# A change to a kernel

A Trainium2 kernel in Tile for eight cores. Each change is traced through the code before it is run; then its result is given, and at the end why.

## The inputs

From the reference program:

~~~python
D_MODEL = 1024
BATCH = 1
SEQ = 2048
DEPTH = 1
GRID_W = 64
CTX_LEN = 256
N_MIXERS = 3
N_ATTN_LAYERS = len(range(0, DEPTH, N_MIXERS))
N_LRU_LAYERS = len(range(1, DEPTH, N_MIXERS))
N_CONV_LAYERS = len(range(2, DEPTH, N_MIXERS))
HEAD_DIM = 64
N_HEADS = D_MODEL // HEAD_DIM
N_KV_HEADS = 4
GROUP = N_HEADS // N_KV_HEADS
WINDOW = 128
BLOCK = 128
ROPE_BASE = 10000.0
D_RNN = D_MODEL
LRU_BLOCK_W = 256
N_LRU_BLOCKS = D_RNN // LRU_BLOCK_W
LRU_CONV_W = 4
LRU_CONV_PAD = (LRU_CONV_W // 2, LRU_CONV_W - 1 - LRU_CONV_W // 2)
LRU_C = 8.0
CONV_K = 31
CONV_PAD = (CONV_K // 2, CONV_K // 2)
N_EXPERTS = 16
D_FF_EXPERT = 2 * D_MODEL
EC_CAPACITY_FACTOR = 2
DEEPNORM_ALPHA = (2 * DEPTH) ** 0.25
DEEPNORM_BETA = (8 * DEPTH) ** -0.25
LN_EPS = 1e-5
NEG_INF = -1e30
kernel_name = "hybrid_interleaved_diffusion_trunk"
~~~

The reference program's inputs, by name, type and shape, before any split over the cores:

~~~text
x: bfloat16 [1, 2048, 1024]
c: bfloat16 [1, 1024]
ctx: bfloat16 [1, 256, 1024]
c_ctx: bfloat16 [1024]
ada_w: bfloat16 [1, 1024, 6144]
ada_b: bfloat16 [1, 6144]
ln1_g: bfloat16 [1, 1024]
ln1_b: bfloat16 [1, 1024]
ln2_g: bfloat16 [1, 1024]
ln2_b: bfloat16 [1, 1024]
attn_w_qkv: bfloat16 [1, 1024, 1536]
attn_sink: bfloat16 [1, 16]
attn_w_o: bfloat16 [1, 1024, 1024]
lru_w_in: bfloat16 [0, 1024, 2048]
lru_conv_w: bfloat16 [0, 4, 1024]
lru_conv_b: bfloat16 [0, 1024]
lru_gate_a_w: bfloat16 [0, 2, 4, 256, 256]
lru_gate_a_b: bfloat16 [0, 2, 1024]
lru_gate_x_w: bfloat16 [0, 2, 4, 256, 256]
lru_gate_x_b: bfloat16 [0, 2, 1024]
lru_lambda: bfloat16 [0, 2, 1024]
lru_w_out: bfloat16 [0, 1024, 1024]
conv_w_in: bfloat16 [0, 1024, 2048]
conv_b_in: bfloat16 [0, 2048]
conv_dw_w: bfloat16 [0, 31, 1024]
conv_dw_b: bfloat16 [0, 1024]
conv_ln_g: bfloat16 [0, 1024]
conv_ln_b: bfloat16 [0, 1024]
conv_w_out: bfloat16 [0, 1024, 1024]
conv_b_out: bfloat16 [0, 1024]
moe_router: bfloat16 [1, 1024, 16]
moe_w1: bfloat16 [1, 16, 1024, 2048]
moe_w3: bfloat16 [1, 16, 1024, 2048]
moe_w2: bfloat16 [1, 16, 2048, 1024]
~~~

## The kernel

This version passes the check below. Parts that the changes do not touch are left out, as marked.

~~~python
import contextlib
import numpy as np
import concourse.bass as bass
from concourse import mybir
from concourse.replica_groups import get_cc_xor_peer_info
BF = mybir.dt.bfloat16
F32 = mybir.dt.float32
U32 = mybir.dt.uint32
I32 = mybir.dt.int32
ALU = mybir.AluOpType
ACT = mybir.ActivationFunctionType
AX = mybir.AxisListType
ET = mybir.EngineType
ALL = [list(range(8))]
MESH = ("core_a", "core_b", "hbm")
ALPHA = 2.0 ** 0.25
EPS = 1e-5
CAP = 256
NREF = 4
WD = 1024
PIECES = [(0, 320), (320, 640), (640, 896), (896, 1024)]
FIN, SLOT = 2, 3
def input_shard_spec():
    return {
        "moe_w1": (None, MESH, None, None),
        "moe_w3": (None, MESH, None, None),
        "moe_w2": (None, MESH, None, None),
    }
def _bf(a):
    import ml_dtypes
    return np.ascontiguousarray(a.astype(ml_dtypes.bfloat16))
def _rope_table():
    n = np.arange(2048)
    inv = 10000.0 ** (-np.arange(16, dtype=np.float64) / 16)
    ang = np.concatenate([(n // 64)[:, None] * inv, (n % 64)[:, None] * inv], axis=-1)
    c, s = np.cos(ang), np.sin(ang)
    return np.concatenate([c, c, -s, s], axis=-1).astype(np.float32)
def _mask_table():
    m = np.zeros((16, 128, 640), np.float32)
    q = np.arange(128)[:, None]
    k = np.arange(128)[None, :]
    for b in range(16):
        m[b, :, 256:384] = np.where((k >= q) & (b > 0), 0, -1e30)
        m[b, :, 512:640] = np.where((k <= q) & (b < 15), 0, -1e30)
    return _bf(m.reshape(2048, 640))
def _row_table():
    r, p = np.arange(8)[:, None], np.arange(256)[None, :]
    return (p // 128 * 1024 + r * 128 + p % 128).astype(np.float32)
# ... lines 49 to 62 left out
def _consts_f32():
    p = np.arange(128)
    j = p % 64
    thr0 = np.where(j == 0, 0.0, 2.0 ** (j - 64.0))
    sel2 = np.stack([p == 0, p == 64], axis=1)
    mask2 = np.stack([p < 64, p >= 64], axis=1)
    wid = np.broadcast_to(64.0 ** -(np.arange(NREF) + 1), (128, NREF))
    return np.ascontiguousarray(
        np.concatenate([np.ones((128, 128)), sel2, j[:, None] / 64.0, thr0[:, None], mask2, wid], axis=1).astype(np.float32)
    )
def kernel(tc, ins, outs):
    nc = tc.nc
    out = outs[0]
    V, S, G, PE = nc.vector, nc.scalar, nc.gpsimd, nc.tensor
# ... lines 77 to 88 left out
    def after(later, earlier):
        tc.add_manual_dep(
            later.ins, earlier.ins.name,
            mybir.DependencyInfo(mybir.DependencyClass.Sync, mybir.DependencyReason.DATA), reason="after",
        )
    def order(later, earlier):
        tc.add_manual_dep(
            later.ins, earlier.ins.name,
            mybir.DependencyInfo(mybir.DependencyClass.NoSync, mybir.DependencyReason.DATA), reason="order",
        )
    with (
        tc.tile_pool(name="keep", bufs=1) as keep,
        tc.tile_pool(name="wts", bufs=6) as wpool,
        tc.tile_pool(name="dr", bufs=1, space=bass.MemoryType.DRAM) as dram,
    ):
        cb = keep.tile([128, 960], BF, name="cb")
        cf = keep.tile([128, 134 + NREF], F32, name="cf")
        ident, ones, tri, iota, blk = (cb[:, i * 128:(i + 1) * 128] for i in range(5))
        e6 = cb[0:6, 640:768]
        agd = dram.tile([2048, 1024], BF, name="agd")
        dense = [dram.tile([2048, b_ - a_], BF, name="dense%d" % i) for i, (a_, b_) in enumerate(PIECES)]
        rows_d = dram.tile([8, 512], F32, name="rows_d")
        vcd = dram.tile([256, 260], BF, name="vcd")
        rr1 = keep.tile([128, 2, 1024], F32, name="rr1")
        mvk = keep.tile([128, 2, 2], F32, name="mvk")
        rsk = keep.tile([128, 2], F32, name="rsk")
        g2r = keep.tile([128, 1024], F32, name="g2r")
        l1g = keep.tile([128, 1024], BF, name="l1g")
        l1b = keep.tile([128, 1024], BF, name="l1b")
        l2g = keep.tile([128, 1024], BF, name="l2g")
        l2b = keep.tile([128, 1024], BF, name="l2b")
        x2 = keep.tile([128, 2, 1024], BF, name="x2")
        aff = keep.tile([128, 8, 2, 2], F32, name="aff")
        a48 = keep.tile([128, 2, 16, 3], BF, name="a48")
        ares = keep.tile([128, 2, 2, 16], F32, name="ares")
        hb = keep.tile([48, 2, 128], BF, name="hb")
        rt = keep.tile([128, 8, 16], BF, name="rt")
        zt = keep.tile([128, 512], BF, name="zt")
        vals = keep.tile([128, 16, 2], F32, name="vals")
        hv = keep.tile([6, 8, 256], BF, name="hv")
        pw = keep.tile([128, 1], F32, name="pw")
        A2 = keep.tile([128, 1024], F32, name="A2")
        B2 = keep.tile([128, 1024], F32, name="B2")
        t2s = [keep.tile([128, 512], F32, name="t2%d" % i) for i in range(2)]
        nmr = keep.tile([128, 1], F32, name="nmr")
        myrow = keep.tile([128, 256], F32, name="myrow")
        idxf = keep.tile([128, 2], F32, name="idxf")
        def load_expert(e):
            lst, dm = {}, []
            for c in range(4):
                for nm in ("moe_w1", "moe_w3"):
                    t = wpool.tile([128, 8, 512], BF, name="wt", tag="wt")
# ... lines 141 to 144 left out
            for c in range(4):
                t = wpool.tile([128, 4, 1024], BF, name="wt", tag="wt")
# ... lines 147 to 151 left out
        with (
            tc.tile_pool(name="att", bufs=1) as at,
            tc.tile_pool(name="attw", bufs=2) as aw,
            tc.tile_pool(name="attw3", bufs=4) as aw3,
            tc.tile_pool(name="psS", bufs=2, space=bass.MemoryType.PSUM) as psS,
            tc.tile_pool(name="psP", bufs=2, space=bass.MemoryType.PSUM) as psP,
            tc.tile_pool(name="psO", bufs=2, space=bass.MemoryType.PSUM) as psO,
            contextlib.ExitStack() as es_,
            contextlib.ExitStack() as xs_,
        ):
            ea = es_.enter_context(tc.tile_pool(name="early", bufs=1))
            ew = es_.enter_context(tc.tile_pool(name="earlyw", bufs=2))
            crow = ea.tile([18, 128], BF, name="crow")
# ... lines 165 to 167 left out
            adaw1 = ea.tile([128, 8, 2, 128], BF, name="adaw1")
            nc.sync.dma_start(out=crow[16:18, :], in_=ins["ada_b"][0:1, bass.ds(pid * 256, 256)].rearrange("o (m f) -> (o m) f", m=2))
            nc.sync.dma_start(out=adaw1[:].rearrange("p k m f -> p k (m f)"), in_=ins["ada_w"][0][:, bass.ds(pid * 256, 256)].rearrange("(k p) f -> p k f", p=128))
            xt = at.tile([128, 2, 1024], BF, name="xt")
            xc = ea.tile([32, 1024], BF, name="xc")
            nc.sync.dma_start(out=xt[:], in_=x[bass.ds(off_own, 256), :].rearrange("(a p) d -> p a d", p=128))
            nc.sync.dma_start(out=xc[:], in_=ctx[bass.ds(pid * 32, 32), :])
            wqt = [wpool.tile([128, 8, 512], BF, name="wt", tag="wt") for _ in range(3)]
# ... lines 176 to 178 left out
            def warm(rhs, n, pool=psP, tag="pt", behind=None):
                wps = pool.tile([128, 512], F32, name="wps", tag=tag)
                for i in range(n):
                    w_i = PE.matmul(wps[:, 0:rhs.shape[-1]], zt[:, 0:128], rhs, start=True, stop=True)
                    if i == 0 and behind is not None:
                        order(w_i, behind)
            warm(zt[:], 6)
            G.memset(pw[:], -0.5)
            qz = at.tile([128, 2, 16, 128], BF, name="qz")
            G.memset(qz[:], 0.0)
            vO = at.tile([128, 2, 4, 65], BF, name="vO")
            vcx = ea.tile([32, 4, 65], BF, name="vcx")
            G.memset(vO[:, :, :, 64:65], 1.0)
            G.memset(vcx[:, :, 64:65], 1.0)
            modA = keep.tile([128, 2, 8, 2], F32, name="modA")
            cps = psO.tile([128, 18], BF, name="cps", tag="op")
            PE.transpose(cps[:], crow[:], ident[0:18, 0:18])
            ccol = ea.tile([128, 18], F32, name="ccol")
            V.tensor_copy(ccol[:], cps[:])
            th = ea.tile([128, 16], F32, name="th")
            S.activation(th[:], ccol[:, 0:16], ACT.Tanh, scale=0.5)
            V.tensor_scalar(th[:], th[:], 0.5, 0.5, op0=ALU.mult, op1=ALU.add)
            scol = ea.tile([128, 2, 8], BF, name="scol")
            V.tensor_mul(scol[:].rearrange("p c k -> p (c k)"), th[:], ccol[:, 0:16])
            warm(adaw1[:, 0:2].rearrange("p k m f -> p (k m f)"), 3)
            mps = psO.tile([128, 2, 2], F32, name="mps", tag="op")
# ... lines 205 to 207 left out
            mym = ea.tile([128, 2, 2], F32, name="mym")
            mym_i = V.tensor_tensor(mym[:], mps[:], ccol[:, 16:18].unsqueeze(2).to_broadcast([128, 2, 2]), op=ALU.add)
            tps = []
            for kk in range(2):
                tp = psP.tile([128, 4, 256], BF, name="tp", tag="pt")
# ... lines 213 to 216 left out
            tpc = psO.tile([128, 8, 32], BF, name="tpc", tag="op")
# ... lines 218 to 225 left out
            rope = ea.tile([128, 2, 128], F32, name="rope")
# ... lines 227 to 230 left out
            mask = at.tile([128, 2, 640], BF, name="mask")
            nc.sync.dma_start(out=mask[:], in_=d_mask[bass.ds(off_own, 256), :].rearrange("(a p) d -> p a d", p=128))
            brow = ea.tile([4, 128], BF, name="brow")
            orow = ea.tile([4, 128], BF, name="orow")
            bof = ea.tile([4, 128], F32, name="bof")
# ... lines 236 to 238 left out
            idf = ea.tile([128, 128], F32, name="idf")
            G.tensor_copy(idf[:], ident)
            sinkb = at.tile([128, 16], BF, name="sinkb")
            nc.sync.dma_start(out=sinkb[:], in_=ins["attn_sink"][0:1, :].to_broadcast([128, 16]))
            uT = ea.tile([128, 8, 256], BF, name="uT")
            uC = ea.tile([128, 8, 32], BF, name="uC")
            for kk in range(2):
                tp = tps[kk]
                for k in range(4):
                    K_ = kk * 4 + k
# ... lines 249 to 252 left out
            ucm = ea.tile([128, 8, 32], F32, name="ucm")
            V.tensor_tensor(ucm[:], tpc[:], modA[:, 1, :, 1:2].to_broadcast([128, 8, 32]), op=ALU.mult)
            V.tensor_tensor(uC[:], ucm[:], modA[:, 0, :, 1:2].to_broadcast([128, 8, 32]), op=ALU.add)
            kO = at.tile([128, 2, 2, 128], BF, name="kO")
            kH = at.tile([128, 2, 2, 128], BF, name="kH")
            vH = at.tile([128, 2, 4, 65], BF, name="vH")
            kC = at.tile([128, 8, 2, 32], BF, name="kC")
            vC = at.tile([128, 2, 260], BF, name="vC")
            kcx = ea.tile([128, 2, 32], BF, name="kcx")
            def rope_mul(ps3, cosb, s1, s2, nsh, eng=V, bufs=None):
                if bufs is None:
                    ta = ew.tile([128, *nsh, 64], F32, name="ropa", tag="ropa")
                    tb = ew.tile([128, *nsh, 64], F32, name="ropb", tag="ropb")
                else:
                    ta, tb = bufs
                eng.tensor_tensor(ta[:], ps3, cosb, op=ALU.mult)
                eng.tensor_tensor(tb[..., 0:32], ps3[..., 32:64], s1, op=ALU.mult)
                eng.tensor_tensor(tb[..., 32:64], ps3[..., 0:32], s2, op=ALU.mult)
                return ta, tb
            kv = psS.tile([128, 2, 2, 256], F32, name="kv", tag="sp")
            kr = ea.tile([128, 2, 4, 64], BF, name="kr")
            for w in range(2):
# ... lines 275 to 277 left out
                if w == 0:
# ... lines 279 to 286 left out
                    kcp = psO.tile([128, 2, 32], F32, name="kcp", tag="op")
# ... lines 288 to 292 left out
            vcp = psO.tile([32, 256], F32, name="vcp", tag="op")
# ... lines 294 to 296 left out
            kp = psP.tile([128, 2, 2, 128], BF, name="kp", tag="pt")
# ... lines 298 to 317 left out
            adaw2 = wpool.tile([128, 8, 512], BF, name="wt", tag="wt")
            after(nc.sync.dma_start(out=adaw2[:], in_=ins["ada_w"][0][:, bass.ds(pid * 512 + 2048, 512)].rearrange("(k p) f -> p k f", p=128)), kO_i)
            wo = at.tile([128, 8, 1024], BF, name="wo")
            v16 = at.tile([16, 128], BF, name="v16")
# ... lines 322 to 330 left out
            for i_ in sm_i:
                order(i_, vc_i)
            def load_wo(k0, k1, behind):
                i_ = nc.sync.dma_start(out=wo[:, k0:k1], in_=ins["attn_w_o"][0].rearrange("(k p) f -> p k f", p=128)[:, k0:k1])
                after(i_, behind)
                order(i_, sm_i[-1])
            qps, qrs = {}, {}
            def qmm(b, h, pool, tag):
                qp = qps[b, h] = pool.tile([128, 512], F32, name="qp", tag=tag)
                for k in range(8):
                    order(PE.matmul(qp[:], uT[:, k, b * 128:b * 128 + 128], wqt[h][:, k, :], start=k == 0, stop=k == 7), kv_last)
            def qrope(b, h):
                E = G if b else V
# ... lines 344 to 350 left out
                qr = ew.tile([128, 4, 2, 64], BF, name="qr", tag="qr")
# ... lines 352 to 361 left out
            def spare(sp):
                return sp[:, 0:256].bitcast(BF).rearrange("p (k t) -> p k t", k=4)
            def qturn(b, h, sp=None):
                qr = qrs[b, h]
                tq = psP.tile([128, 4, 128], BF, name="tq", tag="pt") if sp is None else spare(sp)
                for i in range(4):
                    PE.transpose(tq[:, i, :], qr[:, i].rearrange("p s d -> p (s d)"), ident)
                c_i = V.tensor_copy(qz[0:64, b, h * 8:h * 8 + 4, :], tq[0:64])
                if (b, h) == (0, 1):
                    load_wo(0, 4, c_i)
                S.copy(qz[64:128, b, h * 8 + 4:h * 8 + 8, :], tq[64:128])
# ... lines 373 to 380 left out
            nsink = at.tile([128, 16], F32, name="nsink")
            G.tensor_scalar(nsink[:], sinkb[:], -1.0, None, op0=ALU.mult)
            g1r = at.tile([128, 1024], F32, name="g1r")
            nms = [aw.tile([128, 16], F32, name="nm", tag="nm") for _ in range(2)]
            obs = [aw.tile([128, 16, 64], BF, name="ob", tag="ob") for _ in range(2)]
            oTs = [aw.tile([128, 8, 128], BF, name="oT", tag="oT") for _ in range(2)]
            ops = {}
            def head(b, h):
                g, hh, gp = h // 4, h % 4, h // 8
                if hh == 0 or (b, h) == (1, 14):
                    ops[b, g] = psO.tile([128, 4, 65], F32, name="op", tag="op")
# ... lines 392 to 394 left out
                sp = psS.tile([128, 1024], F32, name="sp", tag="sp")
# ... lines 396 to 401 left out
                sm = aw3.tile([128, 640], F32, name="sm", tag="sm")
# ... lines 403 to 406 left out
                p = aw3.tile([128, 640], BF, name="p", tag="p")
                S.activation(p[:], sm[:], ACT.Exp, bias=nms[b][:, h:h + 1], scale=-1.0)
                pt = psP.tile([128, 5, 128], BF, name="pt", tag="pt")
                for j in range(5):
                    PE.transpose(pt[:, j, :], p[:, j * 128:(j + 1) * 128], ident)
                pT = aw3.tile([128, 5, 128], BF, name="pT", tag="pT")
# ... lines 413 to 421 left out
            def finish(b, g, i0=0, i1=4):
                op, hs = ops[b, g], slice(g * 4 + i0, g * 4 + i1)
                o0, o1 = (0, 2) if i0 else (i0, i1)
                es = aw.tile([128, 4], F32, name="es", tag="es")
                ev = es[:, 0:i1 - i0]
                V.tensor_tensor(ev, nms[b][:, hs], nsink[:, hs], op=ALU.subtract)
                S.activation(ev, ev, ACT.Exp)
                V.tensor_tensor(ev, ev, op[:, o0:o1, 64], op=ALU.add)
                V.reciprocal(ev, ev)
                V.tensor_tensor(obs[b][:, hs, :], op[:, o0:o1, 0:64], ev.unsqueeze(2).to_broadcast([128, i1 - i0, 64]), op=ALU.mult)
            def turn(b, g, sp=None, j0=0, j1=2):
                if sp is None:
                    tq = psP.tile([128, 2, 128], BF, name="tq", tag="pt")[:]
                else:
                    tq = sp[:, 896:1024].bitcast(BF).rearrange("p (k t) -> p k t", k=2)
                for j in range(j0, j1):
                    PE.transpose(tq[:, j, :], obs[b][:, g * 4 + 2 * j:g * 4 + 2 * j + 2, :].rearrange("p a d -> p (a d)"), ident)
                S.copy(oTs[b][:, g * 2 + j0:g * 2 + j1, :], tq[:, j0:j1])
            sts = [aw.tile([128, 4, 6], F32, name="st", tag="st") for _ in range(2)]
            HALF = (slice(0, 512), slice(512, 1024))
            def proj(b, sl, yp, k0, k1):
                for k in range(k0, k1):
                    PE.matmul(yp, oTs[b][:, k, :], wo[:, k, sl], start=k == 0, stop=k == 7)
            def resid(b, i, sl, yp):
                V.scalar_tensor_tensor(rr1[:, b, sl], xt[:, b, sl], ALPHA, yp, op0=ALU.mult, op1=ALU.add)
                V.bn_stats(sts[b][:, i, :], rr1[:, b, sl])
            def stats(b):
                mv, rstd = mvk[:, b, :], rsk[:, b:b + 1]
                V.bn_aggr(mv, sts[b][:, 0:4 - 2 * b].rearrange("p a b -> p (a b)"))
                ve = aw.tile([128, 1], F32, name="ve", tag="ve")
                V.tensor_scalar(ve[:], mv[:, 1:2], EPS, None, op0=ALU.add)
                G.tensor_tensor(rstd, ve[:], pw[:], op=ALU.pow)
            def norm(b, n):
                sl, mv, rstd = HALF[n], mvk[:, b, :], rsk[:, b:b + 1]
                t2 = t2s[n]
                if b == 0 or n == 1:
                    if n == b:
                        V.scalar_tensor_tensor(nmr[:], mv[:, 0:1], -1.0, rstd, op0=ALU.mult, op1=ALU.mult)
                    G.tensor_scalar(t2[:], rr1[:, b, sl], rstd, nmr[:], op0=ALU.mult, op1=ALU.add)
                    G.tensor_tensor(t2[:], t2[:], A2[:, sl], op=ALU.mult)
                    G.tensor_tensor(x2[:, b, sl], t2[:], B2[:, sl], op=ALU.add)
                else:
                    order(V.scalar_tensor_tensor(t2[:], rr1[:, b, sl], mv[:, 0:1], A2[:, sl], op0=ALU.subtract, op1=ALU.mult), hb_i[0])
                    V.scalar_tensor_tensor(x2[:, b, sl], t2[:], rstd, B2[:, sl], op0=ALU.mult, op1=ALU.add)
            rhs_ = [aw.tile([128, 1024], BF, name="rh", tag="rh") for _ in range(2)]
            rTs = [aw.tile([128, 8, 128], BF, name="rT", tag="rT") for _ in range(2)]
            def route_cast(b, n):
                if b == 0:
                    G.tensor_copy(rhs_[b][:, HALF[n]], rr1[:, b, HALF[n]])
                elif n == 0:
                    S.copy(rhs_[b][:, HALF[n]], rr1[:, b, HALF[n]])
                else:
                    G.tensor_copy(rhs_[b][:, 512:768], rr1[:, b, 512:768])
                    S.copy(rhs_[b][:, 768:1024], rr1[:, b, 768:1024])
            def route(b, n, lp, sp=None):
                xp = spare(sp) if sp is not None else (psO if n else psP).tile([128, 4, 128], BF, name="xp", tag="op" if n else "pt")
                for k in range(4):
                    PE.transpose(xp[:, k, :], rhs_[b][:, n * 512 + k * 128:n * 512 + (k + 1) * 128], ident)
                S.copy(rTs[b][:, n * 4:n * 4 + 4, :], xp[:, :, :])
                if lp is not None:
                    logits(b, n * 4, n * 4 + 4, lp)
            def logits(b, k0, k1, lp):
                for k in range(k0, k1):
                    for i in range(2):
                        l_i = PE.matmul(lp, rTs[b][:, k, :], rr2[:, k, i, 0, :], start=k + i == 0, stop=k + i == 8)
                return l_i
            def route_fin(b, lp):
                lu = aw.tile([128, 16], F32, name="lu", tag="lu")
                V.scalar_tensor_tensor(lu[:], c1n[:], mvk[:, b, 0:1], lp, op0=ALU.mult, op1=ALU.add)
                V.scalar_tensor_tensor(lu[:], lu[:], rsk[:, b:b + 1], c0[:], op0=ALU.mult, op1=ALU.add)
                lm = aw.tile([128, 1], F32, name="lm", tag="lm")
                V.tensor_reduce(lm[:], lu[:], AX.X, ALU.max, negate=True)
                ls = aw.tile([128, 1], F32, name="ls", tag="ls")
                ex = aw.tile([128, 16], F32, name="ex", tag="ex")
# ... lines 496 to 502 left out
            def route_out(b):
                hp_ = psP.tile([48, 128], BF, name="hp_", tag="pt")
                t_i = PE.transpose(hp_[:], a48[:, b].rearrange("p e c -> p (e c)"), ident)
                hb_i[0] = V.tensor_copy(hb[:, b, :], hp_[:])
                return t_i
            hb_i = [None]
            def route0(sp):
                lp = sp[:, 0:16]
                logits(0, 0, 8, lp)
                return lp
            def proj0(n):
                sl = slice(n * 256, n * 256 + 256)
                yp = psP.tile([128, 256], F32, name="yp", tag="pt")
                proj(0, sl, yp[:], 0, 8)
                resid(0, n, sl, yp[:])
            wA = {}
            rr2 = at.tile([128, 8, 2, 2, 16], BF, name="rr2")
            c1n = at.tile([128, 16], F32, name="c1n")
            c0 = at.tile([128, 16], F32, name="c0")
            v32 = at.tile([16, 128], F32, name="v32")
            def router_cols(sp):
                vT = sp[:, 0:8].bitcast(BF)
                PE.transpose(vT, v16[:], ident[0:16, 0:16])
                ct = at.tile([128, 4, 8], F32, name="ct")
# ... lines 527 to 533 left out
                ra = at.tile([128, 8, 2, 16], F32, name="ra")
# ... lines 535 to 538 left out
            def router_consts(sp):
                cp = sp[:, 0:64]
                for k in range(8):
                    PE.matmul(cp, ones, rr2[:, k].rearrange("p h a e -> p (h a e)"), start=k == 0, stop=k == 7)
                cs = at.tile([128, 64], F32, name="cs")
                V.tensor_copy(cs[:], cp)
                V.scalar_tensor_tensor(c1n[:], cs[:, 0:16], -1.0, cs[:, 32:48], op0=ALU.mult, op1=ALU.subtract)
                V.tensor_tensor(c0[:], cs[:, 16:32], cs[:, 48:64], op=ALU.add)
            def late_rows(q_i):
                rp = psO.tile([128, 4], F32, name="rp", tag="op")
# ... lines 549 to 551 left out
                rc = ea.tile([128, 4], F32, name="rc")
                V.tensor_copy(rc[:], rp[:])
                rq = psO.tile([4, 128], F32, name="rq", tag="op")
                PE.matmul(rq[:], rc[:], idf[:], start=True, stop=True)
                mrow = ea.tile([4, 128], F32, name="mrow")
# ... lines 557 to 574 left out
                for i, (a_, b_) in enumerate(PIECES):
                    dv = dense[i][:].rearrange("(n p) w -> p n w", p=128)
                    for n in range(0, 16, 4):
                        z_ = nc.sync.dma_start(out=dv[:, n:n + 4, :], in_=zt[:, 0:b_ - a_].unsqueeze(1).to_broadcast([128, 4, b_ - a_]))
                        order(z_, wa_i[4])
                order(wa_i[5], z_)
            lp0 = []
            later = {
# ... lines 583 to 590 left out
            for b in range(2):
                for h in range(16):
                    sp = head(b, h)
                    if h % 4 in (1, 3) and (b, h) not in ((0, 1), (0, 3)):
                        bg = (b, h // 4 - 1) if h > 3 else (0, 3)
                        finish(*bg) if h % 4 == 1 else turn(*bg, sp)
                    if (b, h) in later:
                        later[b, h](sp)
            cc = xs_.enter_context(tc.collective(replica_groups=ALL, shared_outs=[vals[:], hv[:], agd[:]], sems=4))
            cc.remote_dma_broadcast_einops(agd[0:1024, :], x2[:, 0, :], remote_sem=cc.sems[2], repeat="R p d -> S (R p) d")
            ypb = [psS.tile([128, 512], F32, name="ypb", tag="sp") for _ in range(2)]
            for n in range(2):
# ... lines 603 to 617 left out
            lp1 = psO.tile([128, 16], F32, name="lp", tag="op")[:]
# ... lines 619 to 621 left out
            l_i = logits(1, 0, 8, lp1)
            warm(xt[:, 0, 0:512], 6, behind=l_i)
            stats(1)
            route_fin(1, lp1)
            warm(xt[:, 0, 0:512], 3, behind=route_out(1))
            vv = vals[:].rearrange("p (r a) e -> p r (a e)", r=8)
            cc.remote_dma_broadcast_einops(hv[:], hb[:].rearrange("q b t -> q (b t)"), remote_sem=cc.sems[0], rearrange="R (S q) t -> S q R t")
            cc.remote_dma_broadcast_einops(vv, aff[:].rearrange("p s a e -> p s (a e)"), remote_sem=cc.sems[1], rearrange="R p S f -> S p R f")
            norm(1, 0)
            norm(1, 1)
            cc.remote_dma_broadcast_einops(agd[1024:2048, :], x2[:, 1, :], remote_sem=cc.sems[3], repeat="R p d -> S (R p) d")
            cc.wait_inc(cc.sems[0], 16, acquire=[hv[:]])
            cc.wait_inc(cc.sems[1], 16, acquire=[vals[:]])
            cc.wait_inc(cc.sems[2], 16, acquire=[agd[0:1024]])
            cc.wait_inc(cc.sems[3], 16, acquire=[agd[1024:2048]])
            xs_.close()
        with tc.tile_pool(name="srch", bufs=2) as sw, tc.tile_pool(name="moe", bufs=1) as mo, tc.tile_pool(name="moew", bufs=2) as mw:
            wB, _ = load_expert(1)
            idx = mo.tile([128, 2, 2], U32, name="idx")
            gate = mo.tile([128, 2, 2], F32, name="gate")
            onesf, sel2, jdiv, thr0, step = cf[:, 0:128], cf[:, 128:130], cf[:, 130:131], cf[:, 131:132], cb[:, 832:960]
            with tc.tile_pool(name="psV", bufs=1, space=bass.MemoryType.PSUM) as psV, tc.tile_pool(
                name="psT", bufs=1, space=bass.MemoryType.PSUM
            ) as psT, tc.tile_pool(name="srch2", bufs=1) as so:
                jd = so.tile([128, WD], BF, name="jd")
                ja = so.tile([128, 2048 - WD], BF, name="ja")
                V.memset(jd[:, 0:1], 0.0)
                S.activation(ja[:, 0:1], pw[:], ACT.Sign)
                vbd = psV.tile([128, 1024], F32, name="vbd")
                vba = psV.tile([128, 1024], F32, name="vba")
                run = so.tile([128, 32], F32, name="run")
                G.memset(run[:], 1.0)
                G.memset(run[:, 16:17], 0.0)
                iox = so.tile([128, 128, 16], BF, name="iox")
# ... lines 656 to 659 left out
                NA = 2048 - WD
                def count(thr, ind):
                    cd = sw.tile([128, 1], F32, name="cd", tag="cd")
                    ca = sw.tile([128, 1], F32, name="ca", tag="ca")
                    tb = thr
                    if isinstance(thr, list):
                        tb = sw.tile([128, 1], F32, name="tb", tag="tb")
                        S.copy(tb[:], thr[1][:])
                        thr, tb = thr[0][:], tb[:]
                    V.tensor_scalar(jd[:], vbd[:], thr, -(CAP - 0.75 - NA / 2.0), op0=ALU.is_ge, op1=ALU.add, accum_out=cd[:])
                    S.activation(ja[:], vba[:], ACT.Sign, bias=tb, scale=-1.0, accum_out=ca[:])
                    V.scalar_tensor_tensor(ind, ca[:], 0.5, cd[:], op0=ALU.mult, op1=ALU.is_le)
                ind = sw.tile([128, 1], BF, name="ind", tag="ind")
                count(thr0, ind[:])
                n = psT.tile([128, 1], F32, name="n", tag="pp")
                PE.matmul(n[:], blk, ind[:], start=True, stop=True)
                lbits = mo.tile([128, 1], I32, name="lbits")
                lof = lbits[:].bitcast(F32)
                cj = mo.tile([128, 1], F32, name="cj")
                thr = [psT.tile([128, 1], F32, name="thr%d" % i, tag="thr%d" % i) for i in range(2)]
                V.tensor_scalar(lbits[:], n[:], 62.0, 8388608.0, op0=ALU.add, op1=ALU.mult)
                V.scalar_tensor_tensor(cj[:], n[:], 1.5, jdiv, op0=ALU.is_ge, op1=ALU.add)
                t0 = mo.tile([128, 1], F32, name="t0")
                V.tensor_tensor(t0[:], cj[:], lof, op=ALU.mult)
                t0b = mo.tile([128, 1], BF, name="t0b")
                wk = mo.tile([128, NREF], F32, name="wk")
                wkb = mo.tile([128, NREF], BF, name="wkb")
                blkw = mo.tile([128, NREF - 1, 128], BF, name="blkw")
                mw2 = mo.tile([128, 2], F32, name="mw2")
                nw2 = mo.tile([128, 2], BF, name="nw2")
# ... lines 690 to 698 left out
                for a_, b_ in zip(gs[1:], gs):
                    order(a_, b_)
                for i in (1, 0):
                    PE.matmul(thr[i][:], ident, t0b[:], start=True, stop=False, skip_group_check=True)
                for s in range(NREF - 1):
                    ind = sw.tile([128, 1], BF, name="ind", tag="ind")
                    count(thr if s else t0[:], ind[:])
                    for i in (1, 0):
                        PE.matmul(thr[i][:], step, wkb[:, s + 1:s + 2], start=False, stop=False, skip_group_check=True)
                    for i in (1, 0):
                        PE.matmul(thr[i][:], blkw[:, s, :], ind[:], start=False, stop=True, skip_group_check=True)
                ts2 = mo.tile([128, 2], F32, name="ts2")
                V.tensor_scalar(ts2[:], sel2, thr[0][:], None, op0=ALU.mult)
                lo2 = psT.tile([128, 2], F32, name="lo2", tag="ip")
                PE.matmul(lo2[:], onesf, ts2[:], start=True, stop=False)
                PE.matmul(lo2[:], ones, nw2[:], start=False, stop=False)
                ind = sw.tile([128, 1], F32, name="ind", tag="indl")
                count(thr, ind[:])
                ind2 = sw.tile([128, 2], BF, name="ind2", tag="ind2")
                V.tensor_scalar(ind2[:], mw2[:], ind[:], None, op0=ALU.mult)
                PE.matmul(lo2[:], ones, ind2[:], start=False, stop=True)
                sel = mo.tile([128, 2, 16], BF, name="sel")
                V.tensor_tensor(sel[:], vals[:].rearrange("p g e -> p e g"), lo2[:].unsqueeze(2).to_broadcast([128, 2, 16]), op=ALU.is_ge)
                rc = mo.tile([128, 2, 16], BF, name="rc")
                V.tensor_tensor_scan(rc[:].rearrange("p e g -> p (e g)"), run[:], sel[:].rearrange("p e g -> p (e g)"), 0.0, op0=ALU.mult, op1=ALU.add)
                pp = psT.tile([128, 2, 16], F32, name="pp", tag="pp")
                PE.matmul(pp[:].rearrange("p e g -> p (e g)"), ident, rc[:].rearrange("p e g -> p (e g)"), start=True, stop=False)
                PE.matmul(pp[:], tri, rc[:, :, 15:16].to_broadcast([128, 2, 16]), start=False, stop=True)
                pos = mo.tile([128, 2, 16], BF, name="pos")
                up = mo.tile([128, 2, 16], F32, name="up")
                up_i = V.tensor_scalar(up[:], pp[:], 128.5, -128.0, op0=ALU.is_ge, op1=ALU.mult)
                hm = mo.tile([128, 2, 2, 16], BF, name="hm")
                ok = mo.tile([128, 2, 16], BF, name="ok")
# ... lines 732 to 736 left out
                info = mo.tile([128, 16, 2, 3, 2], BF, name="info")
                inf2 = mo.tile([128, 16, 2, 3, 2, 2], BF, name="inf2")
                res = mo.tile([128, 2, 16, 2], F32, name="res")
# ... lines 740 to 747 left out
                for e in range(2):
                    for h in range(2):
# ... lines 750 to 752 left out
                        )
                        if gp is not None:
                            order(gi, gp)
                        gp = gi
                oh = [so.tile([128, 128, 16], BF, name="oh%d" % e) for e in range(2)]
                for e in range(2):
                    ip = psT.tile([128, 3, 2, 2], F32, name="ip", tag="ip")
# ... lines 760 to 772 left out
                    ipc = mo.tile([128, 3, 2, 2], F32, name="ipc%d" % e)
# ... lines 774 to 779 left out
                    wps = psT.tile([128, 512], F32, name="wps", tag="pp")
                    for i in range((6, 2)[e]):
                        w_i = PE.matmul(wps[:], zt[:, 0:128], zt[:], start=True, stop=True)
                        if i == 0:
                            order(w_i, ip_i)
                for a_, b_ in zip(dv[1:], dv):
                    order(a_, b_)
                S.activation(ja[:, 0:1], pw[:], ACT.Silu)
            with (
                contextlib.ExitStack() as es_,
                tc.tile_pool(name="moe2", bufs=1) as mo2,
                tc.tile_pool(name="psH", bufs=2, space=bass.MemoryType.PSUM) as psH,
                tc.tile_pool(name="psX", bufs=4, space=bass.MemoryType.PSUM) as psX,
                tc.tile_pool(name="psY", bufs=2, space=bass.MemoryType.PSUM) as psY,
            ):
                comb = [mo2.tile([128, 8, 2, b_ - a_], BF, name="comb%d" % i) for i, (a_, b_) in enumerate(PIECES)]
                full = [mo2.tile([128, 8, 1024], BF, name="full%d" % a) for a in range(2)]
                LAST = slice(*PIECES[FIN])
                LW, SW = LAST.stop - LAST.start, PIECES[SLOT][1] - PIECES[SLOT][0]
                rhl = mo.tile([128, 2, 2, LW], BF, name="rhl")
                y3 = mo.tile([128, 2, SW], BF, name="y3")
                ag3 = mo2.tile([128, 8, 2, SW], BF, name="ag3")
                idxa = mo2.tile([128, 8, 2], F32, name="idxa")
                ot = mo2.tile([128, 16, 256], BF, name="ot")
                xgs = []
                xgTs = [mo.tile([128, 8, 256], BF, name="xgT%d" % e) for e in range(2)]
                def gather(e):
                    for hf in range(2):
                        xg = (A2, B2)[hf][:, 0:512].bitcast(BF) if e else mw.tile([128, 1024], BF, name="xg", tag="xg")[:]
                        G.indirect_dma_start(
                            out=xg, out_offset=None, in_=agd[:],
                            in_offset=bass.IndirectOffsetOnAxis(ap=idx[:, e, hf:hf + 1], axis=0),
                        )
                        xgs.append(xg)
                def xpose(e, behind=None):
                    for hf in range(2):
                        for q in range(2):
                            xp = psX.tile([128, 4, 128], BF, name="xp", tag="xp")
                            for k in range(4):
                                x_i = PE.transpose(xp[:, k, :], xgs[e * 2 + hf][:, (q * 4 + k) * 128:(q * 4 + k + 1) * 128], ident)
                                if behind is not None:
                                    order(x_i, behind)
                            (S.copy if q else V.tensor_copy)(xgTs[e][:, q * 4:q * 4 + 4, hf * 128:(hf + 1) * 128], xp[:])
                gather(0)
                xpose(0)
                hids = mo.tile([128, 16, 256], BF, name="hid")
                gather(1)
                for e in range(2):
# ... lines 828 to 830 left out
                    for f in range(16):
                        c, fo = f // 4, (f % 4) * 128
                        hp = psH.tile([128, 2, 256], F32, name="hp", tag="hp")
                        for cs_ in ((slice(0, 128), slice(128, 256)) if (e, f) == (0, 0) else (slice(0, 256),)):
                            for i, nm_ in enumerate(("moe_w1", "moe_w3")):
                                for k in range(8):
# ... lines 837 to 839 left out
                        sl_ = mw.tile([128, 256], F32, name="sl_", tag="sl_")
                        S.activation(sl_[:], hp[:, 0, :], ACT.Silu)
                        hm_i = V.tensor_tensor(hid[:, f, :], hp[:, 1, :], sl_[:], op=ALU.mult)
                        if e == 0 and f in (2, 3):
                            b = f - 2
                            i1 = V.tensor_scalar(rr1[:, b, :], rr1[:, b, :], mvk[:, b, 0:1], rsk[:, b:b + 1], op0=ALU.subtract, op1=ALU.mult)
                            order(i1, hm_i)
                            V.scalar_tensor_tensor(rr1[:, b, :], rr1[:, b, :], ALPHA, l1g[:], op0=ALU.mult, op1=ALU.mult)
                            V.scalar_tensor_tensor(rr1[:, b, :], l1b[:], ALPHA, rr1[:, b, :], op0=ALU.mult, op1=ALU.add)
                        if e == 0 and f in (9, 11):
                            b = (f - 9) // 2
                            i1 = V.tensor_copy(rhl[:, b, 0], rr1[:, b, LAST])
                            order(i1, hm_i)
                            V.tensor_tensor(rhl[:, b, 1], rr1[:, b, LAST], rhl[:, b, 0], op=ALU.subtract)
                        if e == 1 and f >= 12:
                            if f == 12:
                                cc.wait_inc(cc.sems[16], 16, acquire=[idxa[:]])
                            for q in range((f - 12) * 4, (f - 12) * 4 + 4):
                                i1 = V.tensor_scalar(ot[:, q, :], myrow[:], idxa[:, q // 2, q % 2:q % 2 + 1], None, op0=ALU.is_equal)
                                order(i1, hm_i)
                    if e == 0:
                        cc = es_.enter_context(tc.collective(replica_groups=ALL, shared_outs=[c_[:] for c_ in comb] + [full[0][:], full[1][:], ag3[:], idxa[:]], sems=18))
                        cc.remote_dma_broadcast_einops(idxa[:], idxf[:], remote_sem=cc.sems[16], repeat="R p h -> S p R h")
                    yt = mo.tile([128, 2, 1024], BF, name="yt%d" % e)
                    for i, (a_, b_) in enumerate(PIECES):
                        W = b_ - a_
                        for a in range(2):
                            yp = psY.tile([128, 512], F32, name="yp", tag="yp")
                            for f in range(16):
                                PE.matmul(yp[:, 0:W], hid[:, f, a * 128:(a + 1) * 128], w["moe_w2", f // 4][:, f % 4, a_:b_], start=f == 0, stop=f == 15)
                            if (e, i) == (1, SLOT):
                                V.scalar_tensor_tensor(y3[:, a, :], yp[:, 0:W], gate[:, e, a:a + 1], g2r[:, a_:b_], op0=ALU.mult, op1=ALU.mult)
                                continue
                            y_i = V.scalar_tensor_tensor(yt[:, a, a_:b_], yp[:, 0:W], gate[:, e, a:a + 1], g2r[:, a_:b_], op0=ALU.mult, op1=ALU.mult)
                            if e and 1 <= i * 2 + a < 5:
                                if i * 2 + a == 1:
                                    cc.wait_inc(cc.sems[SLOT], 16, acquire=[comb[SLOT][:]])
                                for q in range((i * 2 + a) * 2 - 2, (i * 2 + a) * 2):
                                    for b in range(2):
                                        sc_ = slice(*PIECES[SLOT])
                                        order(V.tensor_tensor(rr1[:, b, sc_], rr1[:, b, sc_], comb[SLOT][:, q, b, :], op=ALU.add), y_i)
                            kw = dict(compute_op=ALU.add) if e else {}
                            G.indirect_dma_start(
                                out=dense[i][:], out_offset=bass.IndirectOffsetOnAxis(ap=idx[:, e, a:a + 1], axis=0),
                                in_=yt[:, a, a_:b_], in_offset=None, **kw,
                            )
                        if (e, i) == (1, SLOT):
                            cc.remote_dma_broadcast_einops(ag3[:], y3[:], remote_sem=cc.sems[17], repeat="R p a d -> S p R a d")
                        for q in ((SLOT,), ())[e] if i == SLOT and e == 0 else (((0,), (1,), (), (FIN,))[i] if e else ()):
                            cc.remote_dma_broadcast_einops(comb[q][:], dense[q][:], remote_sem=cc.sems[q], rearrange="R (a S p) d -> S p R a d", sizes={"a": 2, "p": 128})
                for i in (0, 1):
                    cc.wait_inc(cc.sems[i], 16, acquire=[comb[i][:]])
                cc.wait_inc(cc.sems[17], 16, acquire=[ag3[:]])
                cc.wait_inc(cc.sems[FIN], 16, acquire=[comb[FIN][:]])
                rr = [rr1[:, a, :] for a in range(2)]
                st = [mo.tile([128, len(PIECES), 6], F32, name="st%d" % a) for a in range(2)]
                xo = [x2[:, a, :] for a in range(2)]
                mv = [mo.tile([128, 2], F32, name="mv2%d" % a) for a in range(2)]
                rstd = [mo.tile([128, 1], F32, name="rstd2%d" % a) for a in range(2)]
                HV = (slice(0, 512), slice(512, 1024))
                for i in (0, 1, SLOT):
                    a_, b_ = PIECES[i]
                    W = b_ - a_
                    for a in range(2):
                        fp = psY.tile([128, 512], F32, name="fp", tag="yp")
                        if i == SLOT:
                            for k in range(16):
                                PE.matmul(fp[:, 0:W], ot[:, k, a * 128:(a + 1) * 128], ag3[:, k // 2, k % 2, :], start=k == 0, stop=k == 15)
                        else:
                            for k in range(8):
                                PE.matmul(fp[:, 0:W], ident, comb[i][:, k, a, :], start=k == 0, stop=k == 7)
                        V.tensor_tensor(rr[a][:, a_:b_], fp[:, 0:W], rr1[:, a, a_:b_], op=ALU.add)
                        V.bn_stats(st[a][:, i, :], rr[a][:, a_:b_])
                fps = []
                W = LW
                for a in range(2):
                    fp = psY.tile([128, 512], F32, name="fp", tag="yp")
# ... lines 917 to 919 left out
                for a in range(2):
                    for k in range(8):
                        mm_i = PE.matmul(fps[a][:, 0:W], ident, comb[FIN][:, k, a, :], start=False, stop=k == 7)
                        order(mm_i, pre_i)
                    pre_i = mm_i
                    S.copy(rr[a][:, LAST], fps[a][:, 0:W])
                def stat(a):
                    l_ = [
                        V.bn_stats(st[a][:, FIN, :], fps[a][:, 0:W]),
                        V.bn_aggr(mv[a][:], st[a][:].rearrange("p a b -> p (a b)")),
                        V.tensor_scalar(rstd[a][:], mv[a][:, 1:2], EPS, None, op0=ALU.add),
                    ]
                    G.tensor_tensor(rstd[a][:], rstd[a][:], pw[:], op=ALU.pow)
                    return l_
                def ln(a, c_):
                    return [
                        V.scalar_tensor_tensor(rr[a][:, c_], rr[a][:, c_], mv[a][:, 0:1], l2g[:, c_], op0=ALU.subtract, op1=ALU.mult),
                        V.scalar_tensor_tensor(xo[a][:, c_], rr[a][:, c_], rstd[a][:], l2b[:, c_], op0=ALU.mult, op1=ALU.add),
                    ]
                seq = stat(0) + stat(1) + ln(0, HV[0]) + ln(0, HV[1]) + ln(1, HV[0]) + ln(1, HV[1])
                for i_, j_ in zip(seq[1:], seq):
                    order(i_, j_)
                ov = out[0].rearrange("(r a p) d -> p r a d", p=128, a=2)
                GR = (slice(1, 2), slice(2, 4), slice(4, 8))
                OUTS = [(0, -1), (1, -1), (0, 0), (0, 1), (1, 0), (0, 2), (1, 1), (2, -1), (2, 0), (3, -1), (1, 2), (3, 0), (2, 1), (2, 2), (3, 1), (3, 2)]
                for arm in tc.SwitchCoreId([ET.Pool, ET.SP], n=128):
                    r = arm.logical % 8
                    if r == 0:
                        tot_ = [sum(bin(get_cc_xor_peer_info(arm.logical + k, k).peer_dma_mask).count("1") for k in range(g_.start, g_.stop)) for g_ in GR]
                        for q, g_ in OUTS:
                            a, c_ = q // 2, HV[q % 2]
                            if g_ < 0:
                                nc.sync.dma_start(out=ov[:, 0, a, c_], in_=xo[a][:, c_])
                            else:
                                cc.wait_inc(cc.sems[4 + q * 3 + g_], tot_[g_], acquire=[full[a][:, GR[g_], c_]])
                                nc.sync.dma_start(out=ov[:, GR[g_], a, c_], in_=full[a][:, GR[g_], c_])
                    else:
                        p = get_cc_xor_peer_info(arm.logical, r)
                        for q in range(4):
                            a, c_ = q // 2, HV[q % 2]
                            cc.remote_dma(
                                full[a][:, r, c_], xo[a][:, c_], remote_sem=cc.sems[4 + q * 3 + (r > 1) + (r > 3)],
                                pid=p.peer_pid, routing_id=p.peer_routing_id, dma_engine_mask=p.peer_dma_mask,
                            )
                es_.close()
~~~

## The check

Each version is built for the chip and then run in the instruction-level simulator with its race detector on. The run must end, and the outputs must be finite and agree with the reference within bounds. A version can fail by a data race, a semaphore race, a deadlock, NaN or inf, wrong values, a read of memory that it has not written, or a refusal by the build. The simulator fills memory that was never written with NaN and refuses most reads of bytes that still belong to an earlier tile. Tile gives a tile its slot at its first write; tiles of one tag take their slots in the order in which the code first writes them, while other ready work may be reordered; a deadlock over slots is found when the kernel is built. The race detector takes semaphore waits and drains, with what follows from them, as order. Queue order serves between TensorE's matmuls and transposes, except in the row-tile case below; on another engine it does not order a compute instruction's write after an earlier compute instruction's read, whatever the distance. It also counts as data races, when nothing orders them, two engines on one PSUM bank and 32-partition quadrant, reads included; two matmuls from different row tiles of one tiling mode into one bank and quadrant; and two Pool instructions in which different Q7 cores both read or both write the same 16 partitions, the cores being counted from each operand's start partition. A wait on an engine's compute instruction covers its earlier compute instructions. Most reads of SBUF or PSUM bytes last written under another tensor's name are refused, padding included.

## Change 1, to the kernel above

~~~diff
--- before.py
+++ after.py
@@ -820,6 +820,7 @@
                                 if behind is not None:
                                     order(x_i, behind)
                             (S.copy if q else V.tensor_copy)(xgTs[e][:, q * 4:q * 4 + 4, hf * 128:(hf + 1) * 128], xp[:])
+                put = {}
                 gather(0)
                 xpose(0)
                 hids = mo.tile([128, 16, 256], BF, name="hid")
@@ -879,14 +880,20 @@
                                         sc_ = slice(*PIECES[SLOT])
                                         order(V.tensor_tensor(rr1[:, b, sc_], rr1[:, b, sc_], comb[SLOT][:, q, b, :], op=ALU.add), y_i)
                             kw = dict(compute_op=ALU.add) if e else {}
-                            G.indirect_dma_start(
+                            put[e, i, a] = G.indirect_dma_start(
                                 out=dense[i][:], out_offset=bass.IndirectOffsetOnAxis(ap=idx[:, e, a:a + 1], axis=0),
                                 in_=yt[:, a, a_:b_], in_offset=None, **kw,
                             )
+                            if e and a:
+                                tc.declare_no_dep(put[1, i, 1].ins, put[1, i, 0].ins, reason="rows")
+                                for q in range(2):
+                                    after(put[1, i, 1], put[0, i, q])
                         if (e, i) == (1, SLOT):
                             cc.remote_dma_broadcast_einops(ag3[:], y3[:], remote_sem=cc.sems[17], repeat="R p a d -> S p R a d")
                         for q in ((SLOT,), ())[e] if i == SLOT and e == 0 else (((0,), (1,), (), (FIN,))[i] if e else ()):
                             cc.remote_dma_broadcast_einops(comb[q][:], dense[q][:], remote_sem=cc.sems[q], rearrange="R (a S p) d -> S p R a d", sizes={"a": 2, "p": 128})
+                            for a in range(2):
+                                after(cc.last_trigger, put[e, q, a])
                 for i in (0, 1):
                     cc.wait_inc(cc.sems[i], 16, acquire=[comb[i][:]])
                 cc.wait_inc(cc.sems[17], 16, acquire=[ag3[:]])
~~~

### Trace

1. The diff, hunk by hunk.
   - Hunk 1: `put = {}`, a Python dict, no memory.
   - Hunk 2a: each expert scatter is stored as `put[e, i, a]`. Its operands (`dense[i]`, `idx[:, e, a:a + 1]`, `yt[:, a, a_:b_]`) are unchanged.
   - Hunk 2b: for e=1, a=1, the dependency of `put[1, i, 1]` on `put[1, i, 0]` is declared away, and `after` edges go to `put[0, i, 0]` and `put[0, i, 1]`.
   - Hunk 2c: after each broadcast of `dense[q]`, `cc.last_trigger` gets `after` edges to `put[e, q, 0]` and `put[e, q, 1]`.
   - No tile, tag, bank, shape or semaphore number changes.

2. Dict keys. e=0 stores keys for i=0..3, a=0,1: eight entries. In e=1, `(1, SLOT)` hits `continue` for both halves, so only i=0,1,2 store keys: six entries. `put[1, i, 0]` is stored one trip before a=1 reads it. Broadcasts are: e=0, i=3 with q=3, reading `put[0,3,0..1]`; e=1, i=0 with q=0; i=1 with q=1; i=2 with none; i=3 with q=FIN=2, reading `put[1,2,0..1]`. Every key exists, and `put[1,3,*]` is never read.

3. Shadowed names. The inner `for q in range(2)` ends before the broadcast loop binds its own q. The new `for a in range(2)` follows the a-loop; the ag3 broadcast does not use a. The next i rebinds both.

4. May the two e=1 accumulates be in flight together? The Trainium skill, on DMA engines, says that an accumulate reads its destination and writes it later, losing another write of the same bytes that lands in between. So do they share bytes? Column a=0 of `idx` holds list positions 1..128 of expert e, and a=1 holds 129..256: `up` subtracts 128 from positions at or above 128.5, with `hm` splitting the halves. Positions come from a running count of `sel`, so one token has one position per expert, and the filled slots of the halves name different rows. The threshold search targets CAP=256 with four refinements by 64, 24 bits below a binade, so both lists fill except on ties. Row r of `dense[0]` covers 640 bytes of its own; `dense[2]` rows have 512. Disjoint rows give disjoint bytes. Whether the detector uses the rows or the whole tensor is not printed; the check speaks of the same memory.

5. Expert 1 against expert 0. One token can be chosen by both experts, so `put[1, i, 1]` may meet rows of either `put[0, i, 0]` or `put[0, i, 1]`. The order used to pass through `put[1, i, 0]`. Now `after(put[1, i, 1], put[0, i, q])` runs for q=0 and q=1 with a Sync class, so both completions are waited for. For i=0: `put[0,0,0]` and `put[0,0,1]`; i=2 likewise.

6. Zero fill. `dense[i]` is cleared by four DMAs from `zt`. Does `put[1, i, 1]` still follow them? Its two waits are on e=0 scatters, whose own dependencies on the fills stand, and semaphore order carries over. An accumulate onto unfilled bytes is thus excluded.

7. The reader. The broadcast of `dense[q]` formerly could rely on `put[1, q, 1]`, which implied `put[1, q, 0]`. With that link gone, `put[1, q, 0]` could be in flight while the broadcast reads. The two `after(cc.last_trigger, put[e, q, a])` edges name both writers. Would an earlier trigger escape? One broadcast call is followed directly by its edges, before any other remote call, so the trigger belongs to it; whether a call emits several is not printed. For i=3, e=1 the ag3 broadcast precedes that of FIN, and the edge attaches to the latter.

8. Source side and cycles. `yt[:, 0, ...]` and `yt[:, 1, ...]` are separate slices, each written by its own `y_i`, and e has its own `yt%d`. `idx` columns were read by earlier scatters too. All new edges point to earlier code, so no cycle arises. Two Pool-issued DMAs in flight were already present in `gather`, with Tile assigning semaphores.

9. Weighing. The riskiest access is `put[1, i, 1]` overlapping `put[1, i, 0]`; distinct rows close it, and `after(cc.last_trigger, put[e, q, a])` closes the broadcast read. Every order formerly carried through the removed edge is restated. What remains is whether the detector sees rows and whether one trigger covers a broadcast. The forecast is a pass, with a data race as the alternative.

Verdict before the run: it passes the check (chance of passing: 75 in 100).

### Result

The version failed with a data race.

~~~text
concourse.bass_interp.WorkerRaceCondition: Worker process crashed during simulation: 5 (exit code 1)
Worker 5 raised bass_rust.RaceCondition: Single-core race (core 4)
READ(dense0_107) without proper synchronization with prior op WRITE(dense0_107) that updates DMASW4_88 to 32, but this READ only waited on DMASW4_88 >= 16. Both are SDMA packets (numbered per (queue, engine) ring, over the whole run, in the order their producers registered them): prior is packet #12 on SWDGE queue 0 (qPoolDynamic) engine 0; current is packet #13 on SWDGE queue 0 (qPoolDynamic) engine 15: different SDMA engines of one queue, and nothing but a waited semaphore orders packets across engines. Remedy: wait the earlier DMA's semaphore before issuing the later one, or keep every pack [cut]
Prior Instruction I-3455 :  PL DMACopy wait:S[DVE_88]>=267 out=[dt.bfloat16@dense0_107_set:[[320, 2048], [1, 320]]] in=[dt.bfloat16@yt1_3434_set:[[2048, 128], [1, 320]], dt.uint32@idx_2287_set+2:[[4, 128], [1, 1]], R[Pool_last_index_3453]] queue=qPoolDynamic mode=Copy oob_is_err=True cce_op=AluOpType.add single_packet=False ant_dge_precooked=False  update:S[DMASW4_88]+=16 layer=timed_kernel
Current Instruction I-3481 :  PL DMACopy wait:S[DVE_88]>=268 out=[dt.bfloat16@dense0_107_set:[[320, 2048], [1, 320]]] in=[dt.bfloat16@yt1_3434_set+1024:[[2048, 128], [1, 320]], dt.uint32@idx_2287_set+3:[[4, 128], [1, 1]], R[Pool_last_index_3479]] queue=qPoolDynamic mode=Copy oob_is_err=True cce_op=AluOpType.add single_packet=False ant_dge_precooked=False  update:S[DMASW5_88]+=16 layer=timed_kernel
Prior Instruction Traceback:
File "kernel.py", line 883, in kernel
~~~

## Why change 1 failed

Another version passed the same check. Against the failing version:

~~~diff
--- before.py
+++ after.py
@@ -820,7 +820,13 @@
                                 if behind is not None:
                                     order(x_i, behind)
                             (S.copy if q else V.tensor_copy)(xgTs[e][:, q * 4:q * 4 + 4, hf * 128:(hf + 1) * 128], xp[:])
-                put = {}
+                def send(q, behind=None):
+                    if behind is not None:
+                        m_i = G.memset(t2s[0][:], 0.0)
+                        order(m_i, behind)
+                    cc.remote_dma_broadcast_einops(comb[q][:], dense[q][:], remote_sem=cc.sems[q], rearrange="R (a S p) d -> S p R a d", sizes={"a": 2, "p": 128})
+                    if behind is not None:
+                        order(cc.last_trigger, m_i)
                 gather(0)
                 xpose(0)
                 hids = mo.tile([128, 16, 256], BF, name="hid")
@@ -880,20 +886,16 @@
                                         sc_ = slice(*PIECES[SLOT])
                                         order(V.tensor_tensor(rr1[:, b, sc_], rr1[:, b, sc_], comb[SLOT][:, q, b, :], op=ALU.add), y_i)
                             kw = dict(compute_op=ALU.add) if e else {}
-                            put[e, i, a] = G.indirect_dma_start(
+                            p_i = G.indirect_dma_start(
                                 out=dense[i][:], out_offset=bass.IndirectOffsetOnAxis(ap=idx[:, e, a:a + 1], axis=0),
                                 in_=yt[:, a, a_:b_], in_offset=None, **kw,
                             )
-                            if e and a:
-                                tc.declare_no_dep(put[1, i, 1].ins, put[1, i, 0].ins, reason="rows")
-                                for q in range(2):
-                                    after(put[1, i, 1], put[0, i, q])
-                        if (e, i) == (1, SLOT):
-                            cc.remote_dma_broadcast_einops(ag3[:], y3[:], remote_sem=cc.sems[17], repeat="R p a d -> S p R a d")
-                        for q in ((SLOT,), ())[e] if i == SLOT and e == 0 else (((0,), (1,), (), (FIN,))[i] if e else ()):
-                            cc.remote_dma_broadcast_einops(comb[q][:], dense[q][:], remote_sem=cc.sems[q], rearrange="R (a S p) d -> S p R a d", sizes={"a": 2, "p": 128})
-                            for a in range(2):
-                                after(cc.last_trigger, put[e, q, a])
+                            if e and i and not a:
+                                send(i - 1, p_i)
+                        if i == SLOT:
+                            if e:
+                                cc.remote_dma_broadcast_einops(ag3[:], y3[:], remote_sem=cc.sems[17], repeat="R p a d -> S p R a d")
+                            send(FIN if e else SLOT)
                 for i in (0, 1):
                     cc.wait_inc(cc.sems[i], 16, acquire=[comb[i][:]])
                 cc.wait_inc(cc.sems[17], 16, acquire=[ag3[:]])
~~~

The pair is I-3455, `put[1, 0, 0]` (`idx` +2, `yt1`), and I-3481, `put[1, 0, 1]` (`idx` +3, `yt1` +1024). Both accumulate into `dense0` with `cce_op=AluOpType.add`, so the second reads what the first may still write. `tc.declare_no_dep(put[1, i, 1].ins, put[1, i, 0].ins, reason="rows")` took away the wait that Tile had drawn. I-3455 raises DMASW4_88 to 32, yet I-3481 was ordered only behind a count of 16.

The deciding rule is in the message: nothing but a waited semaphore orders packets on engines 0 and 15. The same two scatters stood in the kernel above; Tile's dependency on `dense[0]` protected them there.

In hunk 2 the repair deletes the `declare_no_dep`, so that dependency and its wait return. This gives real order, not a muted report.

For a chip, the Trainium skill's DMA page speaks of lost accumulates to the same bytes, and `up` and `hm` place different list positions in the two columns, hence different rows where both lists are filled. Part of the `idx` code is left out, and no chip was run.

The trace in hindsight. Step 4 asked the right question and did not finish it. It argued that the rows differ, then admitted "Whether the detector uses the rows or the whole tensor is not printed" and added "the check speaks of the same memory", which the check nowhere says of two DMAs. Step 9 nevertheless wrote "distinct rows close it". The rows exist only as run-time values in `idx`; the operand in the code is `out=dense[i][:]`, the whole tensor, for both halves, with `compute_op=ALU.add` making each a read as well. With the dependency declared away and no new edge between the two, the printed lines left no waited semaphore between overlapping operands.

Step 8 leaned on a false precedent: "Two Pool-issued DMAs in flight were already present in `gather`". Those only read `agd` and write separate buffers (for expert 1, parts of `A2` and `B2`), so they say nothing about two accumulates into one tensor.

Step 4's "both lists fill except on ties" was also more than the printed lines show. Steps 5 to 7 checked the replacement edges, but none of those edges joins the failing pair.

To carry over. When a change declares away the dependency between two indirect DMAs into one tensor, show that their run-time rows differ in every slot, unfilled ones included, or keep the semaphore wait.
